# A change to a kernel

A Trainium2 kernel in raw Bass. Each change is traced through the code before it is run; then its result is given, and at the end why.

## The inputs

From the reference program:

~~~python
D_MODEL = 1024
BATCH = 1
SEQ = 512
DEPTH = 2
GRID_W = 64
CTX_LEN = 256
HEAD_DIM = 64
MIX_WIDTH = D_MODEL
ATT_WIDTH = MIX_WIDTH // 2
RET_WIDTH = MIX_WIDTH // 4
FOURIER_WIDTH = MIX_WIDTH - ATT_WIDTH - RET_WIDTH
ATT_Q_HEADS = ATT_WIDTH // HEAD_DIM
ATT_KV_HEADS = ATT_Q_HEADS // 4
ATT_GROUP = ATT_Q_HEADS // ATT_KV_HEADS
KV_WIDTH = ATT_KV_HEADS * HEAD_DIM
WINDOW = 128
BLOCK = 128
RET_HEADS = RET_WIDTH // HEAD_DIM
RET_CHUNK = 128
FOURIER_GROUPS = 4
FOURIER_DIM = FOURIER_WIDTH // FOURIER_GROUPS
PROJ_SIZES = (ATT_WIDTH, KV_WIDTH, KV_WIDTH, RET_WIDTH, RET_WIDTH, RET_WIDTH, RET_WIDTH, RET_WIDTH, FOURIER_WIDTH)
PROJ_WIDTH = ATT_WIDTH + 2 * KV_WIDTH + 5 * RET_WIDTH + FOURIER_WIDTH
D_FF = 4 * D_MODEL
N_MOD = 6
ROPE_BASE = 10000.0
EPS = 1e-6
NEG_INF = -1e30
kernel_name = 'hybrid_parallel_heads_dit_block'
_drawn_inputs = setup_inputs
def setup_inputs(seed: int = 0) -> dict:
    key = jax.random.key(seed)
    ks = jax.random.split(key, 20)
    f32 = jnp.float32
    def nrm(k, shape, scale):
        return jax.random.normal(k, shape, f32) * scale
    base_logit = jnp.asarray(np.log(2.0 ** (5 + np.arange(RET_HEADS)) - 1.0), f32)
    return {
        'x': nrm(ks[0], (BATCH, SEQ, D_MODEL), 1.0),
        'c': nrm(ks[1], (BATCH, D_MODEL), 1.0),
        'ctx': nrm(ks[2], (BATCH, CTX_LEN, D_MODEL), 1.0),
        'c_ctx': nrm(ks[3], (D_MODEL,), 1.0),
        'w_mod': nrm(ks[4], (DEPTH, D_MODEL, N_MOD * D_MODEL), 0.5 * D_MODEL ** -0.5),
        'b_mod': nrm(ks[5], (DEPTH, N_MOD * D_MODEL), 0.01),
        'norm1_g': 1.0 + nrm(ks[6], (DEPTH, D_MODEL), 0.01),
        'norm2_g': 1.0 + nrm(ks[7], (DEPTH, D_MODEL), 0.01),
        'w_in': nrm(ks[8], (DEPTH, D_MODEL, PROJ_WIDTH), D_MODEL ** -0.5),
        'w_out': nrm(ks[9], (DEPTH, MIX_WIDTH, D_MODEL), MIX_WIDTH ** -0.5),
        'q_norm_g': 1.0 + nrm(ks[10], (DEPTH, HEAD_DIM), 0.01),
        'k_norm_g': 1.0 + nrm(ks[11], (DEPTH, HEAD_DIM), 0.01),
        'attn_sink': nrm(ks[12], (DEPTH, ATT_Q_HEADS), 0.5),
        'ret_decay_logit': base_logit[None, None, :] + nrm(ks[13], (DEPTH, 2, RET_HEADS), 0.1),
        'ret_gn_g': 1.0 + nrm(ks[14], (DEPTH, RET_WIDTH), 0.01),
        'fourier_w': nrm(ks[15], (DEPTH, FOURIER_GROUPS, FOURIER_DIM, FOURIER_DIM), FOURIER_DIM ** -0.5),
        'w_ff1': nrm(ks[16], (DEPTH, D_MODEL, D_FF), D_MODEL ** -0.5),
        'w_ff2': nrm(ks[17], (DEPTH, D_FF, D_MODEL), D_FF ** -0.5),
    }
def setup_inputs(seed=0):
    import zlib
    import numpy as np
    out = dict(_drawn_inputs(seed))
    spreads = {}
    factors = {'norm1_g': 8.0,
     'norm2_g': 8.0,
     'q_norm_g': 8.0,
     'k_norm_g': 8.0,
     'attn_sink': 8.0,
     'ret_gn_g': 8.0}
    for name, (base, spread) in spreads.items():
        noise = np.random.default_rng([zlib.crc32(name.encode()), seed]).standard_normal(out[name].shape)
        drawn = base * np.exp(spread * noise) if base else spread * noise
        out[name] = jnp.asarray(drawn.astype(out[name].dtype))
    for name, factor in factors.items():
        out[name] = (out[name] * factor).astype(out[name].dtype)
    return out
~~~

## The kernel

This version passes the check below. Parts that the changes do not touch are left out, as marked.

~~~python
import concourse.bass as bass
from concourse import mybir
from contextlib import ExitStack
P = 128
D, DEPTH, LAT, CTX = 1024, 2, 512, 256
KT = D // P
NT, NL = (LAT + CTX) // P, LAT // P
COLS = LAT + CTX
HD = 64
FL, FC = LAT // 2 + 1, CTX // 2 + 1
GROUPS = [(0, 512), (512, 512), (1024, 512), (1536, 512), (2048, 256)]
DFF = 4096
CHUNK = 4
NCHUNK = DFF // P // CHUNK
UE = 1024
UP, UO, UF = 18, 8, 64
TAIL = 12
BASE = [0, UP + UO + UF + TAIL]
# ... lines 19 to 25 stand in the diff
WARM = 8
T_ID, T_ROPE = 0, 128
T_TMP = T_ROPE + NL * 256
TMP_DPOS, TMP_DNEG, TMP_MPOS, TMP_MNEG, TMP_C, TMP_S, TMP_IDX, TMP_XI = 0, 128, 256, 384, 512, 640, 768, 772
TMP_W = TMP_XI + 2 * P
T_MASK = T_TMP + TMP_W
TABLE = T_MASK + 2 * 5 * P
def proj_tiles(layer):
    out = []
    for g, (_, n) in enumerate(GROUPS):
        for t in range(NT):
            if layer == DEPTH - 1 and t >= NL and g in (0, 3, 4):
                continue
            out.append((g, t, 256 if (layer == DEPTH - 1 and t >= NL and g == 1) else n))
    return out
def build(nc, a):
# ... lines 42 to 46 left out
    def overlay(*plans):
        got = []
        for n, plan in enumerate(plans):
            inner = ExitStack()
            target = stack if n == len(plans) - 1 else inner
            got.append([target.enter_context(nc.sbuf_tensor(*p)) for p in plan])
            inner.close()
        return got
    X = sb("X", [P, KT, COLS])
    (rs,), (Ahi, Alo) = overlay(
        [("ret_scratch", [P, 24, 512], fp32)],
        [("Ahi", [P, KT, COLS], f32r), ("Alo", [P, KT, COLS], f32r)])
    (Xin, rows, modst), (Zc,), (Pb, PTs, AO, klk, modat, matt, kh), (Hhi, Hlo, tmpt), (Shi, Slo), (Pq, Pk, Pr, Pg, Pu) = overlay(
        [("Xin", [P, NT, D], fp32), ("rows", [P, 2, P], fp32),
         ("modst", [P, NST, UE], fp32)],
        [("Zc", [P, 2, 2, CTX], fp32)],
        [("Pb", [P, 2, 640], fp32), ("PTs", [P, 2, 640], fp32), ("AO", [P, 512], fp32), ("klk", [P, NT, 512], f32r),
         ("modat", [P, NSA, UE], fp32), ("matt", [P, 2, 2, MCH], fp32), ("kh", [P, 2, COLS], f32r)],
        [("Hhi", [P, 2, CHUNK, COLS], f32r), ("Hlo", [P, 2, CHUNK, COLS], f32r), ("tmpt", [P, 1536], fp32)],
        [("Shi", [P, STASH, UE], f32r), ("Slo", [P, STASH, UE], f32r)],
        [("Pq", [P, NT, 512], fp32), ("Pk", [P, NT, 512], fp32), ("Pr", [P, NT, 512], fp32),
         ("Pg", [P, NT, 512], fp32), ("Pu", [P, NT, 256], fp32)])
    PG = [Pq, Pk, Pr, Pg, Pu]
    (Tb, Ab, sqb, _, macc), (outs,), (_, _, scr), (_, _, masks), (qT, kT, rqT, rkT) = overlay(
        [("Tb", [P, 2, COLS], fp32), ("Ab", [P, 2, COLS], fp32), ("sqb", [P, 2, COLS], fp32), ("skip_scr", [P, COLS], fp32),
         ("macc", [P, 2, 512], fp32)],
        [("outs", [P, NL, D], fp32)],
        [("skip_q", [P, 4, COLS], fp32), ("skip_k", [P, COLS], fp32), ("scr", [P, 3, 512], fp32)],
        [("skip_qT", [P, 4, COLS], fp32), ("skip_kT", [P, COLS], fp32), ("masks", [P, 2, 5 * P], fp32)],
        [("qT", [P, 4, COLS], fp32), ("kT", [P, COLS], fp32), ("rqT", [P, 2, COLS], fp32), ("rkT", [P, 2, COLS], fp32)])
    raw = sb("raw", [P, 2, UE])
    (qs,), (W3,), (modraw,) = overlay([("qs", [P, 2, 2, 4, P], f32r)], [("W3", [P, 2, UE], f32r)], [("modraw", [P, 2, UE], fp32)])
    Whi = sb("Whi", [P, 2, UE], f32r)
    Wlo = sb("Wlo", [P, 2, UE], f32r)
    raw3 = macc[:, :, :].rearrange("p a b -> p (a b)")
    raws = [raw[:, 0, :], raw[:, 1, :], raw3]
    whis = [Whi[:, 0, :], Whi[:, 1, :], W3[:, 0, :]]
    wlos = [Wlo[:, 0, :], Wlo[:, 1, :], W3[:, 1, :]]
# ... lines 85 to 87 left out
    warm = sb("warm", [P, 1])
# ... lines 89 to 109 left out
    ssq = sb("ssq", [P, NT, 10])
# ... lines 111 to 117 left out
    epst = sb("epst", [P, 1])
# ... lines 119 to 124 left out
    ps6, ps7 = pb("ps6", 512), pb("ps7", 512)
    tokbank = [psA[:, 0:512], psA[:, 512:1024], psB[:, 0:512], psB[:, 512:1024], psS[:, 0:512], psS[:, 512:1024]]
    names = """consts_in late_in xa_in xb_in third_hi third_lo mid_step dft_in row_copied row_turned tmp_in stored rows_T par_ready csil_ready mod_pe mod_first mod_used mod_step modp_ready mod_red mod_evac xT_ready x_ready
        stat_sq stat_done sq_sum rt_sqrt rstd_ready rb_ready dve a_full a_hi a_lo_even a_lo_odd hi_done lo_done unit_done proj_ready p_ready qk_var qk_sqrt
        q_ready k_ready rq_ready rk_ready tr_ready tr_evac za_evac zb_evac zc_evac y_ready y_hi y_lo
# ... lines 130 to 136 stand in the diff
    modat_in = [stack.enter_context(nc.semaphore(f"modat_in{i}")) for i in range(NSA)]
    modst_in = [stack.enter_context(nc.semaphore(f"modst_in{i}")) for i in range(NST)]
    evac_index, n = {}, 0
    for l in range(DEPTH):
        for g, t, _ in proj_tiles(l):
# ... lines 142 to 144 left out
    CW = [COLS, LAT]
    LATENT, CONTEXT, BOTH = (0, LAT), (LAT, COLS), (0, COLS)
# ... lines 147 to 149 left out
    LIN_FF = [16, LIN[1] + 8]
    RES = [0, 88]
    RES_FF = [16, RES[1] + 8]
    HID = [0, 36]
# ... lines 154 to 168 left out
    ITEMS = []
# ... lines 170 to 209 left out
    def kl_at(g):
        return klk[:, 3 * g:3 * g + 3, 256:512]
    NST_E = 2 * (NT - 1)
    Q_TR = [TR_FIRST[l] + TT[l] + 3 for l in range(DEPTH)]
    def norm_at(j):
        return (Tb, Ab)[j // 2 % 2][:, j % 2, :]
    OUT_PARTS = ((0, 3), (3, 6), (6, 7), (7, 8))
# ... lines 217 to 223 stand in the diff
        return S[a_lo_name(j)], 4 * n + j // 2 + 1
    TAIL0 = UP + UO + 64
    THIRD = BASE[1] + UP + UO + 2
    def in_tail(u):
        return TAIL0 <= u < BASE[1]
# ... lines 229 to 275 left out
    def _(sp):
        def w_load(u, slot, dst, src, first):
            if not first:
                sp.wait_ge(S["lo_done"], (slot_before(u) if isinstance(u, int) else u - 2) + 1)
            sp.dma_start(dst, src).then_inc(raw_in[slot], 16)
# ... lines 281 to 285 left out
        r2 = lambda slot: raw[:, slot, :].rearrange("p (k n) -> p k n", k=2)
# ... lines 287 to 290 left out
        def proj_src(l, u):
            g, part = u // 4, u % 4
            c0, n = GROUPS[g]
            k = 2 if n == 512 else 4
            v = a["w_in"][l].rearrange("(k p) n -> p k n", p=P)
            return v[:, part * k:(part + 1) * k, c0:c0 + n]
# ... lines 297 to 300 left out
        def tmp_load(l):
# ... lines 302 to 304 left out
            sp.dma_start(tmpt[:, 0:TMP_W], a["table"][:, T_TMP:T_MASK]).then_inc(S["tmp_in"], 16)
# ... lines 306 to 310 left out
        sp.dma_start(rows[0:96, 0, :], a["b_mod"].rearrange("l (t p) -> (l t) p", p=P)).then_inc(con, 16)
        for i, nme in enumerate(("norm1_g", "norm2_g")):
            sp.dma_start(rows[16 * i:16 * i + 16, 1, :], a[nme].rearrange("l (t p) -> (l t) p", p=P)).then_inc(con, 16)
        sp.dma_start(rows[32:40, 1, :], a["c"].rearrange("o (t p) -> (o t) p", p=P)).then_inc(con, 16)
        sp.dma_start(rows[40:48, 1, :], a["c_ctx"].rearrange("(t p) -> t p", p=P)).then_inc(con, 16)
        def first_mod(i):
            if i >= NST:
                before = i - NST
                sp.wait_ge(S[("mod_first", "mod_pe")[before % 2]], before // 2 + 1)
            w = 8 * (1 - i % 2) + i // 2
            sp.dma_start(modst[:, i % NST, :].rearrange("p (k n) -> p k n", k=2), mod_src(0, w // 4, w % 4)).then_inc(modst_in[i % NST], 16)
        def x_load(half, sem):
            for t in range(NT):
                rows_ = a["x"][0, t * P:(t + 1) * P] if t < NL else a["ctx"][0, (t - NL) * P:(t - NL + 1) * P]
                sp.dma_start(Xin[:, t, half * 512:half * 512 + 512], rows_[:, half * 512:half * 512 + 512]).then_inc(S[sem], 16)
        for i in range(16):
            first_mod(i)
            if i == 2:
# ... lines 329 to 336 stand in the diff
        sp.dma_start(dlog[:, :, :], a["ret_decay_logit"].rearrange("l a h -> l (a h)").partition_broadcast(P)).then_inc(late_, 16)
        tmp_load(0)
        def beside(w):
            m_load(w, w % 2, m2(w % 2), mod_src(0, w // 4, w % 4))
        def amid(i):
# ... lines 342 to 345 left out
            sp.dma_start(modat[:, i % NSA, :].rearrange("p (k n) -> p k n", k=2), mod_src(0, 7 + i // 4, i % 4)).then_inc(modat_in[i % NSA], 16)
# ... lines 347 to 349 left out
        for l in range(DEPTH):
            u0 = BASE[l]
            for u in range(UP):
                dst = (r2 if u < 16 else r4)((u0 + u) % 2)
                if u0 + u >= 2:
                    w_load(u0 + u, (u0 + u) % 2, dst, proj_src(l, u), False)
# ... lines 356 to 370 left out
            for u in range(2, UO):
                if u == 3:
                    sp.wait_ge(S["xq_ready"], 2 * (l * NT + TT[l]))
                    sp.wait_ge(S["sc_ready"], l * NT + TT[l])
                    for i in (0, 1):
                        sp.dma_start(masks[:, i, :], a["table"][:, T_MASK + i * 5 * P:T_MASK + (i + 1) * 5 * P]).then_inc(S[("mask_even", "mask_odd")[i]], 16)
# ... lines 377 to 389 left out
            def half(c, mod):
# ... lines 391 to 421 left out
            for i, (w, c, k) in enumerate(last):
                u = uf + 60 + i
                x = raws[slot_of(u)]
                if u == TAIL0:
                    sp.wait_ge(S["mod_evac"], 24)
# ... lines 427 to 430 left out
        for m0, m1 in OUT_PARTS:
            sp.wait_ge(S["out_a"], m1)
            sp.dma_start(a["out"][0].rearrange("(t p) d -> p t d", p=P)[:, :, m0 * P:m1 * P], outs[:, :, m0 * P:m1 * P]).then_inc(S["stored"], 16)
        sp.wait_ge(S["stored"], 16 * len(OUT_PARTS))
    @blk.gpsimd
    def _(pool):
        nc.gpsimd.memset(WCS[:, :, :, :], 0.0).then_inc(S["pool_init"], 1)
        nc.gpsimd.memset(ones[:, :], 1.0).then_inc(S["pool_init"], 1)
        nc.gpsimd.memset(epst[:, :], EPS).then_inc(S["pool_init"], 1)
        nc.gpsimd.memset(SD[:, :, :, :, :], 0.0).then_inc(S["sd_zero"], 1)
        def low_parts(u0, u1):
            with pool.Fori(u0 // 2, u1 // 2) as i:
                for s in range(2):
                    pool.wait_ge(S["hi_done"], i * 2 + s + 1)
                    nc.gpsimd.tensor_tensor(Wlo[:, s, :], raw[:, s, :], Whi[:, s, :], ALU.subtract).then_inc(S["lo_done"], 1)
        def low_part(u):
            pool.wait_ge(S["hi_done"], u + 1)
            nc.gpsimd.tensor_tensor(Wlo[:, u % 2, :], raw[:, u % 2, :], Whi[:, u % 2, :], ALU.subtract).then_inc(S["lo_done"], 1)
        steps = [0, 0]
        def rotate(v, t, ready, out_sem):
# ... lines 451 to 461 left out
            nc.gpsimd.tensor_tensor(v, tmp[:, 0:256], tmp[:, 256:512], ALU.add).then_inc(out_sem, 1)
        def norm(n):
            c0, c1 = NORMS[n][2]
            for j in range(1, KT, 2):
                pool.wait_ge(S["a_hi"], 8 * n + j + 1)
                nc.gpsimd.tensor_tensor(Alo[:, j, c0:c1], norm_at(j)[:, c0:c1], Ahi[:, j, c0:c1], ALU.subtract).then_inc(S["a_lo_odd"], 1)
        def mid(i):
# ... lines 469 to 472 left out
            x = [src[:, kk * MCH:(kk + 1) * MCH].unsqueeze(1).to_broadcast([P, 2, MCH]) for kk in range(2)]
            col = [csil[:, 2 * part + kk, :].unsqueeze(2).to_broadcast([P, 2, MCH]) for kk in range(2)]
            steps[1] += 1
            nc.gpsimd.tensor_tensor(acc if part == 0 else macc[:, :, :], x[0], col[0], ALU.mult).then_inc(S["mid_step"], 1)
            pool.wait_ge(S["mid_step"], steps[1])
            if part:
                steps[1] += 1
                nc.gpsimd.tensor_tensor(acc, acc, macc[:, :, :], ALU.add).then_inc(S["mid_step"], 1)
                pool.wait_ge(S["mid_step"], steps[1])
            nc.gpsimd.tensor_tensor(macc[:, :, :], x[1], col[1], ALU.mult).then_inc(S["mod_step"], 3)
            pool.wait_ge(S["mod_step"], wd * 3 + 3)
            nc.gpsimd.tensor_tensor(acc, acc, macc[:, :, :], ALU.add).then_inc(S["mod_used"], 1)
        def low_stash(i):
            if i == 0:
                pool.wait_ge(S["mod_used"], MID + 8 - MOD0)
            if i == NSA:
                pool.wait_ge(S["modp_ready"], 7)
# ... lines 490 to 495 stand in the diff
                norm(0)
                low_parts(2, 10)
                pool.wait_ge(S["late_in"], 48)
                for i in range(8):
# ... lines 500 to 502 left out
                    rotate(Pk[:, i % 4, 256:512] if i < 4 else Pr[:, i % 4, 0:256], i % 4, evac_index[0, 1 if i < 4 else 2, i % 4],
# ... lines 504 to 508 left out
            pool.wait_ge(S["unit_done"], UP * (l + 1))
# ... lines 510 to 534 left out
            nc.gpsimd.memset(klk[:, :, 256:512].bitcast(fp32), 0.0).then_inc(S["kl_zero"], 1)
            pool.wait_ge(S["kl_zero"], l + 1)
            for g in range(2):
# ... lines 538 to 541 left out
                nc.gpsimd.tensor_tensor(kl_at(g)[q], thirds(kT[q, :]), thirds(kh[q, g, :]), ALU.subtract).then_inc(S["kl_ready"], 1)
            pool.wait_ge(S["kl_ready"], 2 * l + 2)
            for t in range(TT[l]):
# ... lines 545 to 554 left out
                nc.gpsimd.tensor_tensor(sum_at(t), cent_at(t)[:, 0:256], cent_at(t)[:, 256:512], ALU.add).then_inc(S["ro_ready"], 1)
            uf = BASE[l] + UP + UO
            if l == 0:
# ... lines 558 to 568 left out
                for u in range(uf + 60, BASE[1] + 2):
                    pool.wait_ge(S["hi_done"], u + 1)
                    i = slot_of(u)
                    nc.gpsimd.tensor_tensor(wlos[i], raws[i], whis[i], ALU.subtract).then_inc(S["lo_done"], 1)
            else:
# ... lines 574 to 577 left out
                pool.wait_ge(S["hi_done"], THIRD + 1)
                nc.gpsimd.memset(spare[:, 0:1], 0.0).then_inc(S["lo_done"], 1)
# ... lines 580 to 583 left out
    def _(act):
        def hi(slot, round_, sem, value):
# ... lines 586 to 588 left out
            nc.scalar.activation(whis[slot], raws[slot], ACT.Copy).then_inc(S["hi_done"], 1)
        def hi_static(u):
            if u < UNITS:
                sem, value = unit_through(slot_before(u)) if u >= 2 else (None, 0)
                if u == TAIL0:
                    sem, value = "mod_used", MOD1 + 48 - MOD0
                hi(slot_of(u), raw_count(u) - 1, sem, value)
        act_count = [0]
        def link(ins):
            ins.then_inc(S["act"], 1)
            act_count[0] += 1
            act.wait_ge(S["act"], act_count[0])
        def hi_stash(i):
# ... lines 602 to 606 left out
            nc.scalar.activation(Shi[:, i, :], raw[:, u % 2, :], ACT.Copy).then_inc(S["hi_done"], 1)
        def stat_squares(n, m, ready, value):
# ... lines 609 to 614 left out
            nc.scalar.activation(sqb[:, m % 2, c0:c1], X[:, m, c0:c1], ACT.Square).then_inc(S["stat_sq"], 1)
        def norm_root(n):
            t0, t1 = NORMS[n][2][0] // P, NORMS[n][2][1] // P
            act.wait_ge(S["stat_done"], n + 1)
            sums = psS[:, t0:t1] if n else ssq[:, :, 0]
            nc.scalar.activation(rstd[:, 0, t0:t1], sums, ACT.Sqrt, scale=1.0 / D, bias=epst[:, 0:1]).then_inc(S["rt_sqrt"], 1)
        def norm_hi(n, k):
# ... lines 622 to 627 left out
            last.then_inc(S["a_hi"], 1)
# ... lines 629 to 632 left out
        def prep(l):
            act.wait_ge(S["prep_lg"], 4 * l + 1)
            link(nc.scalar.activation(lgt[:, 1, 0:8], lgt[:, 0, 0:8], ACT.Exp, scale=-1.0))
            nc.scalar.activation(lgt[:, 2, 0:8], lgt[:, 1, 0:8], ACT.Ln, bias=1.0).then_inc(S["prep_e"], 1)
        def qk_root(l):
            act.wait_ge(S["qk_var"], l + 1)
            nc.scalar.activation(srt[:, :, :], ssq[:, :, :], ACT.Sqrt).then_inc(S["qk_sqrt"], 1)
        def prep_tables(l):
# ... lines 641 to 643 left out
            for d in range(2):
                dist = tmpt[:, (TMP_DPOS, TMP_DNEG)[d]:(TMP_DPOS, TMP_DNEG)[d] + P]
                for h in range(4):
                    nc.scalar.activation(decay[:, d, HPOS[h], :], dist, ACT.Exp, scale=lgt[:, 3, 4 * d + h:4 * d + h + 1]).then_inc(S["prep_act"], 1)
                nc.scalar.activation(ZE[:, d, :], lg[:, 4 * d:4 * d + 4], ACT.Exp, scale=tmpt[:, TMP_IDX + d:TMP_IDX + d + 1]).then_inc(S["prep_act"], 1)
                for q in range(2):
# ... lines 650 to 692 stand in the diff
                if last_of_group:
                    g = u // 4
                    if g == 4:
                        act.wait_ge(S["prep_dm"], 2 * l + 2)
                    for j, (gg, t, w) in enumerate(tiles):
                        if gg != g:
                            continue
                        sem, value = proj_signal(l, g, t)
                        act.wait_ge(S[sem], value)
                        dst, src = PG[g][:, t, 0:w], tokbank[t][:, 0:w]
# ... lines 703 to 708 left out
                        else:
                            nc.scalar.activation(dst, src, ACT.Silu if g == 3 else ACT.Copy).then_inc(S["p_ready"], 1)
# ... lines 711 to 736 left out
            def key_hi(g):
                for half_ in range(2):
                    nc.scalar.activation(kh[64 * half_:64 * half_ + 64, g, :], kT[64 * g:64 * g + 64, :], ACT.Copy).then_inc(S["kq_hi"], 1)
# ... lines 740 to 745 left out
            if l == 0:
                act.wait_ge(S["mod_used"], DFT_FIRST[0] + NL + 1 - MOD0)
                for s in range(2):
                    zc = psS[:, s * 512:(s + 1) * 512].rearrange("p (a b) -> p a b", a=2)
                    nc.scalar.activation(Zc[:, s, :, 0:FC], zc[:, :, 0:FC], ACT.Copy)
                    nc.scalar.activation(Zc[:, s, :, FC:CTX], zc[:, :, CTX - FC:0:-1], ACT.Copy, scale=1.0 - 2 * s).then_inc(S["zc_evac"], 1)
            key_hi(1)
            def query_hi(b):
                if b >= 2:
                    act.wait_ge(S["s_ready"], ITEM_FIRST[l] + 8 * (b - 1))
                for g in range(2):
                    q = slice(64 * g, 64 * g + 64)
                    nc.scalar.activation(qs[q, b % 2, g, :, :], qT[q, :, b * P:(b + 1) * P], ACT.Copy).then_inc(S["qb_hi"], 1)
            n_items = 8 * TT[l]
            if l == 0:
                act.wait_ge(S["y_ready"], 1)
                nc.scalar.activation(Ahi[:, 6:8, LAT:COLS], psB[:, 0:512].rearrange("p (a b) -> p a b", a=2), ACT.Copy).then_inc(S["y_hi"], 1)
            query_hi(0)
            def y_high(c):
                act.wait_ge(S["y_ready"], 2 * l + 2 + c)
                nc.scalar.activation(Ahi[:, 6 + c, 0:LAT], psS[:, c * 512:c * 512 + 512], ACT.Copy).then_inc(S["y_hi"], 1)
            def retention(s):
                if 1 <= s < TT[l] + 1:
# ... lines 769 to 772 left out
                    nc.scalar.activation(sq_at(t), psS[:, (t % 2) * 512:(t % 2) * 512 + 512], ACT.Square, scale=HD ** -0.5).then_inc(S["g_sq"], 1)
                    act.wait_ge(S["g_var"], r + 1)
                    nc.scalar.activation(gst[:, t % 3, 2, :], gst[:, t % 3, 1, :], ACT.Sqrt, bias=epst[:, 0:1]).then_inc(S["g_sqrt"], 1)
                if 3 <= s < TT[l] + 3:
                    t, r = s - 3, l * NT + s - 3
                    act.wait_ge(S["rT_ready"], r + 1)
                    nc.scalar.activation(Ahi[:, 4:6, t * P:(t + 1) * P], (ps6, ps7)[t % 2][:, 0:256].rearrange("p (a b) -> p a b", a=2), ACT.Copy).then_inc(S["rT_hi"], 1)
            def attention(s):
                if 2 <= s < n_items + 2:
# ... lines 782 to 786 left out
                    nc.scalar.activation(PTs[:, it % 2, 0:w], psS[:, 0:w], ACT.Copy).then_inc(S["pt_evac"], 1)
                if s < n_items:
                    it = ITEM_FIRST[l] + s
                    _, b, h, k = ITEMS[it]
# ... lines 791 to 795 left out
                    nc.scalar.activation(Pb[:, it % 2, 0:w], pair[it % 2][:, 0:w], ACT.Exp, bias=nm[:, q, h:h + 1],
                                         scale=-1.0, accum_out=den[:, q, h:h + 1]).then_inc(S["s_exp"], 1)
# ... lines 798 to 802 left out
                if s >= 12 and (s - 12) % 8 == 0 and (s - 12) // 8 < TT[l]:
                    b = (s - 12) // 8
                    act.wait_ge(S["aoT_ready"], l * NT + b + 1)
                    nc.scalar.activation(Ahi[:, 0:4, b * P:(b + 1) * P], (ps6, ps7)[b % 2][:, :].rearrange("p (a b) -> p a b", a=4), ACT.Copy).then_inc(S["aoT_hi"], 1)
# ... lines 807 to 816 left out
            def relu(f, hpar, p, k, value, span, at=0, later=False):
                c0, c1 = span
                act.wait_ge(S["lin_ready"], value)
                nc.scalar.activation(Tb[:, k % 2, c0:c1], pair[p][:, at + c0:at + c1], ACT.Relu).then_inc(S["relu_done"], 1)
                if not later:
                    hidden_hi(f, hpar, k, span)
            def hidden_hi(f, hpar, k, span):
                c0, c1 = span
                act.wait_ge(S["h_full"], f + 1)
                nc.scalar.activation(Hhi[:, hpar, k, c0:c1], Ab[:, k % 2, c0:c1], ACT.Copy).then_inc(S["h_hi"], 1)
            first, lin, hid = (0, CW[l]) if l else LATENT, LIN_FF[l], HID[l]
# ... lines 828 to 877 left out
            def half(c, par):
# ... lines 879 to 914 left out
    def _(dve):
        V = nc.vector
        counts = {"rq_ready": NL, "rk_ready": NL}
        def link(ins, sem="dve"):
            counts[sem] = counts.get(sem, 0) + 1
            ins.then_inc(S[sem], 1)
            dve.wait_ge(S[sem], counts[sem])
        def bc(ap, axis, shape):
            return ap.unsqueeze(axis).to_broadcast(shape)
        def mod_op(used, w, wd, part, src, acc, kk, s):
# ... lines 925 to 934 left out
            else:
                ins = V.scalar_tensor_tensor(out=acc[:, s, :], in0=src[:, kk * MCH:(kk + 1) * MCH], scalar=col,
# ... lines 937 to 942 left out
        def mod_unit_lat(used, w, wd, part, src, acc):
# ... lines 944 to 946 left out
            else:
                dve.wait_ge(used, w)
                ins = V.scalar_tensor_tensor(out=acc[:, 0, :], in0=src[:, 0:MCH], scalar=col[:, 0], in1=acc[:, 0, :], op0=ALU.mult, op1=ALU.add)
# ... lines 950 to 953 left out
        def mod_reduce(l, chunk, g, streams=2, banks=(ps6[:, :], ps7[:, :])):
            dve.wait_ge(S["modp_ready"], g + 1)
            for s in range(streams):
                V.tensor_reduce(modT[:, l, bass.ds(chunk * 4, 4), s], banks[s].rearrange("p (t k) -> p t k", t=4),
                                axis=AX, op=ALU.add).then_inc(S["mod_red"], 3 - streams)
            dve.wait_ge(S["mod_red"], g * 2 + 2)
            V.tensor_tensor(modT[:, l, bass.ds(chunk * 4, 4), 0:streams], modT[:, l, bass.ds(chunk * 4, 4), 0:streams],
                            bc(bmodT[:, l, bass.ds(chunk * 4, 4)], 2, [P, 4, streams]), ALU.add).then_inc(S["mod_evac"], 1)
# ... lines 962 to 969 left out
        def norm_low(n, j):
            l, k, span = NORMS[n]
            dve.wait_ge(S["a_hi"], 8 * n + j + 1)
# ... lines 973 to 976 left out
        def norm_full(n, j):
# ... lines 978 to 980 left out
            if j >= 4 and j % 2:
                dve.wait_ge(*a_lo(n, j - 4))
# ... lines 983 to 997 left out
        def sq_add(n, m):
# ... lines 999 to 1002 left out
            V.tensor_tensor(sq_sums[:, c0:c1], sqb[:, 0, c0:c1] if m == 1 else sq_sums[:, c0:c1], sqb[:, m % 2, c0:c1], ALU.add).then_inc(S["sq_sum"], 1)
# ... lines 1004 to 1035 left out
        dve.wait_ge(S["pool_init"], 3)
        dve.wait_ge(S["rows_T"], 2)
        link(V.tensor_copy(bmodT[:, :, :].rearrange("p a b -> p (a b)"), ps7[:, 0:96]), "par_ready")
        link(V.tensor_copy(parT[:, :], ps7[:, 96:144]), "par_ready")
        dve.wait_ge(S["csil_ready"], 1)
        maccs = [macc[:, :, :], Tb[:, :, 0:MCH]]
        def start(i):
            dve.wait_ge(modst_in[2 * i % NST], 16 * (2 * i // NST + 1))
            mod_unit(S["mod_first"], i, i, i % 4, modst[:, 2 * i % NST, :], (macc[:, :, :], Ab[:, :, 0:MCH])[i // 4])
        def shifts(c):
            dve.wait_ge(S["row_turned"], c + 1)
            V.tensor_tensor(modT[:, 0, 4 * c:4 * c + 4, :], psS[:, 512 * c:512 * c + 8].rearrange("p (t s) -> p t s", t=4),
                            bc(bmodT[:, 0, 4 * c:4 * c + 4], 2, [P, 4, 2]), ALU.add).then_inc(S["mod_evac"], 1)
        for i in range(6):
            start(i)
        mod_reduce(0, 2, 0)
        shifts(0)
        start(6)
        norm_root(0)
# ... lines 1055 to 1063 stand in the diff
        gain(0, 0, 4, 8)
        for j in range(2, KT):
            norm_full(0, j)
        dve.wait_ge(S["late_in"], 48)
        link(V.tensor_scalar(nsink[:, :, :], sinkb[:, :, :], -1.0, None, ALU.mult))
        def resid(l, chunk, m, p, value, span):
            dve.wait_ge(S["lin_ready"], value)
            for c0, c1, s in columns_of(span):
                last = V.scalar_tensor_tensor(out=X[:, m, c0:c1], in0=pair[p][:, c0:c1], scalar=modT[:, l, 8 * chunk + m, s:s + 1],
                                              in1=X[:, m, c0:c1], op0=ALU.mult, op1=ALU.add)
# ... lines 1074 to 1078 left out
        for l in range(DEPTH):
# ... lines 1080 to 1082 left out
            def rotate(v, nh, C, Sn, r, out_sem):
# ... lines 1084 to 1092 left out
                link(V.tensor_tensor(v, scr[:, 1, 0:n], scr[:, 2, 0:n], ALU.add), out_sem)
# ... lines 1094 to 1109 left out
            def qk(t):
                for v, nh, c0, i, sem in ((Pq[:, t, :], 8, 0, 0, "q_ready"), (Pk[:, t, 0:P], 2, 8, 1, "k_ready")):
# ... lines 1112 to 1117 left out
                    else:
                        link(V.tensor_tensor(v3, v3, bc(qkg[:, i, :], 1, [P, nh, HD]), ALU.mult), sem)
# ... lines 1120 to 1138 left out
            for u in range(2, UP):
                if l == 0:
                    if u in (8, 12, 16):
                        mod_reduce(0, u // 4 + 2, u // 4)
                    if u == 4:
                        dve.wait_ge(*a_lo(0, KT - 1))
# ... lines 1145 to 1169 left out
            def y_low(c):
                dve.wait_ge(S["y_hi"], 2 * l + 2 + c)
                V.tensor_tensor(Alo[:, 6 + c, 0:LAT], psS[:, c * 512:c * 512 + 512], Ahi[:, 6 + c, 0:LAT], ALU.subtract).then_inc(S["y_lo"], 1)
            def y_context():
                dve.wait_ge(S["y_hi"], 1)
                V.tensor_tensor(Alo[:, 6:8, LAT:COLS], psB[:, 0:512].rearrange("p (a b) -> p a b", a=2), Ahi[:, 6:8, LAT:COLS], ALU.subtract).then_inc(S["y_lo"], 1)
            def query_lo(b, g):
                dve.wait_ge(S["qb_hi"], 2 * (l * NT + b) + g + 1)
                q, across = slice(64 * g, 64 * g + 64), slice(64 - 64 * g, 128 - 64 * g)
                V.tensor_tensor(qs[across, b % 2, g, :, :], qT[q, :, b * P:(b + 1) * P], qs[q, b % 2, g, :, :], ALU.subtract).then_inc(S["qb_lo"], 1)
            n_items = 8 * TT[l]
            def retention(s):
# ... lines 1182 to 1193 left out
                if 1 <= s < TT[l] + 1:
# ... lines 1195 to 1200 left out
                    V.tensor_tensor(cent_at(t), psS[:, (t % 2) * 512:(t % 2) * 512 + 512], Pg[:, t, :], ALU.mult).then_inc(S["g_cent"], 1)
# ... lines 1202 to 1212 left out
            def attention(s):
# ... lines 1214 to 1223 left out
                if s < n_items:
                    it = ITEM_FIRST[l] + s
                    _, b, h, k = ITEMS[it]
# ... lines 1227 to 1230 left out
                    V.tensor_tensor_reduce(out=pair[it % 2][:, 0:w], in0=pair[it % 2][:, 0:w], in1=mask_of(b), scale=-HD ** -0.5,
                                           scalar=nsink[:, l, h:h + 1], op0=ALU.add, op1=ALU.min,
                                           accum_out=nm[:, b % 2, h:h + 1]).then_inc(S["s_max"], 1)
# ... lines 1234 to 1309 left out
            def half(c, par, streams, span=(0, CW[l])):
# ... lines 1311 to 1342 left out
            if l == 0:
# ... lines 1344 to 1349 left out
                dve.wait_ge(S["mod_evac"], 24)
# ... lines 1351 to 1379 left out
    def _(pe):
        mm = nc.tensor.matmul
# ... lines 1382 to 1392 left out
        def token_sums(n, squares, first, last_):
            ts = token_tiles(n)
# ... lines 1395 to 1402 left out
        def stats_last(n):
            pe.wait_ge(S["stat_sq"], 8 * n)
            token_sums(n, sqb[:, 1], False, True).then_inc(S["stat_done"], 1)
# ... lines 1406 to 1408 left out
        def spread(n):
            pe.wait_ge(S["rstd_ready"], n + 1)
            for t in token_tiles(n):
                last = tr(ps6[:, t * P:(t + 1) * P] if t < NL else ps7[:, (t - NL) * P:(t - NL + 1) * P], rstd[:, 1, t:t + 1].to_broadcast([P, P]))
            last.then_inc(S["rb_ready"], 1)
# ... lines 1414 to 1430 left out
        tr(ps7[:, 0:96], rows[0:96, 0, :], 96).then_inc(S["rows_T"], 1)
        tr(ps7[:, 96:144], rows[0:48, 1, :], 48).then_inc(S["rows_T"], 1)
        pe.wait_ge(S["csil_ready"], 1)
        maccs = [macc[:, :, :], Tb[:, :, 0:MCH]]
        def first_mod(i):
            c, part, slot = i // 4, i % 4, (2 * i + 1) % NST
            pe.wait_ge(modst_in[slot], 16 * ((2 * i + 1) // NST + 1))
# ... lines 1438 to 1441 left out
        def turn_row(c):
            pe.wait_ge(S["row_copied"], c + 1)
            for t in range(4):
                last = tr(psS[:, 512 * c + 2 * t:512 * c + 2 * t + 2], mod_row[:, t * P:(t + 1) * P], 2)
            last.then_inc(S["row_turned"], 1)
        def x_turn(m):
            if m == 0:
                pe.wait_ge(S["xa_in"], 16 * NT)
            if m == 4:
                pe.wait_ge(S["xb_in"], 16 * NT)
            if m >= 2:
                pe.wait_ge(S["x_ready"], m - 1)
            for t in range(NT):
                last = tr(pair[m % 2][:, t * P:(t + 1) * P], Xin[:, t, m * P:(m + 1) * P])
            last.then_inc(S["xT_ready"], 1)
        for i in range(4):
            first_mod(i)
            x_turn(2 * i)
            x_turn(2 * i + 1)
# ... lines 1461 to 1469 stand in the diff
        for l in range(DEPTH):
            u0, uf = BASE[l], BASE[l] + UP + UO
# ... lines 1472 to 1478 stand in the diff
                part = u % 4
                parts = 4 if n == 512 else 2
                uu = u0 + u
# ... lines 1482 to 1489 stand in the diff
                        stats(4)
                    if part == 0 and g > 0:
                        prev = max(gg for gg, tt, _ in tiles if tt == t and gg < g) if any(tt == t and gg < g for gg, tt, _ in tiles) else None
                        if prev is not None:
                            pe.wait_ge(S["p_ready"], evac_index[l, prev, t])
                    for kk in range(nk):
                        k = part * nk + kk
                        if t == 0 and g == 0:
                            pe.wait_ge(*a_lo(3 * l, k))
                        if l and t == NL and g == 1:
                            pe.wait_ge(*a_lo(4, k))
# ... lines 1501 to 1504 left out
                        ah, al = Ahi[:, k, t * P:(t + 1) * P], Alo[:, k, t * P:(t + 1) * P]
                        wh, wl = Whi[:, uu % 2, cs], Wlo[:, uu % 2, cs]
                        first, fin = part == 0 and kk == 0, part == parts - 1 and kk == nk - 1
                        out = tokbank[t][:, 0:w]
                        mm(out, ah, wh, start=first, stop=False)
                        mm(out, ah, wl, start=False, stop=False)
                        last = mm(out, al, wh, start=False, stop=fin)
                    if t == here[-1][0]:
                        last.then_inc(S["unit_done"], 1)
# ... lines 1514 to 1519 left out
                for c in ([u // 4 + 3] if l == 0 and u in (7, 11, 15) else []):
                    pe.wait_ge(S["prep_wd"], 2)
                    pe.wait_ge(S["mod_evac"], c)
                    mod_sums(S["mod_used"], 4 * c + 3 - MOD0, 4 * c - 5, maccs[c % 2])
            pe.wait_ge(S["p_ready"], max(v for (ll, _, _), v in evac_index.items() if ll == l))
# ... lines 1525 to 1558 left out
            if l == 0:
                pe.wait_ge(S["mod_evac"], 7)
# ... lines 1561 to 1638 left out
            def attention(s):
# ... lines 1640 to 1642 left out
                if s < n_items:
                    it = ITEM_FIRST[l] + s
                    _, b, h, k = ITEMS[it]
# ... lines 1646 to 1677 left out
                if 3 <= s < n_items + 3:
                    it = ITEM_FIRST[l] + s - 3
                    _, b, h, k = ITEMS[it]
# ... lines 1681 to 1703 left out
            def tile(dst, weights, offs, hi_, lo_, span, opens=True, closes=True):
                for c0, c1, _ in reversed(columns_of(span)):
                    for i, off in enumerate(offs):
                        wh, wl = weights[0][:, off:off + P], weights[1][:, off:off + P]
                        first, fin = opens and i == 0, closes and i == len(offs) - 1
# ... lines 1709 to 1806 left out
            def half(c, par, streams, span=rows_all):
# ... lines 1808 to 1897 left out
    before, after = np.where(k >= q, 0.0, -1e30), np.where(k <= q, 0.0, -1e30)
# ... lines 1899 to 1949 left out
~~~

## The check

Each version is built for the chip and then run in the instruction-level simulator with its race detector on. The run must end, and the outputs must be finite and agree with the reference within bounds. A version can fail by a data race, a semaphore race, a deadlock, NaN or inf, wrong values, a read of memory that it has not written, or a refusal by the build. The simulator fills memory that was never written with NaN and refuses most reads of bytes that still belong to an earlier tile. The race detector takes semaphore waits and drains, with what follows from them, as order. Queue order serves between TensorE's matmuls and transposes, except in the row-tile case below; on another engine it does not order a compute instruction's write after an earlier compute instruction's read, whatever the distance. It also counts as data races, when nothing orders them, two engines on one PSUM bank and 32-partition quadrant, reads included; two matmuls from different row tiles of one tiling mode into one bank and quadrant; and two Pool instructions in which different Q7 cores both read or both write the same 16 partitions, the cores being counted from each operand's start partition. A wait on an engine's compute instruction covers its earlier compute instructions. Most reads of SBUF or PSUM bytes last written under another tensor's name are refused, padding included.

## Change 1, to the kernel above

~~~diff
--- before.py
+++ after.py
@@ -19,7 +19,7 @@
 UNITS = 2 * (UP + UO + UF) + TAIL
 NMOD = 48
 MCH = 512
-NST = 5
+NST = 7
 NSA = 4
 STASH = 6
 EPS = 1e-6
@@ -130,7 +130,7 @@
         kz_ready kv_ready st_ready sc_ready md_ready sd_zero xq_ready gg_ready rot_step ret_ready g_cent g_sq g_gate g_var g_sqrt g_inv v_sum v_ready ro_ready rT_ready rT_hi rT_lo
         kq_hi kl_ready kl_zero qb_hi qb_lo s_ready s_max s_exp pt_ready pt_evac pv_ready es_in es_out ao_ready aoT_ready aoT_hi aoT_lo
         lin_ready relu_done h_full h_hi h_lo resid_done prep_lg prep_e prep_act prep_w prep_wd prep_dm out_T out_a
-        act pool_init mask_even mask_odd""".split()
+        act x_squared pool_init mask_even mask_odd""".split()
     S = {n: stack.enter_context(nc.semaphore(n)) for n in names}
     raw_in = [stack.enter_context(nc.semaphore(f"raw_in{i}")) for i in range(3)]
     mod_in = [stack.enter_context(nc.semaphore(f"mod_in{i}")) for i in range(2)]
@@ -217,7 +217,7 @@
     out_banks = [psS[:, 0:512], psS[:, 512:1024], ps6[:, :], ps7[:, :]]
     sq_sums = Ab[:, 0, :]
     sq_flat = sqb[:, :, :].rearrange("p a b -> p (a b)")
-    sq_junk, mod_row = sq_flat[:, 0:D], sq_flat[0:2, D:D + MCH]
+    sq_junk, mod_row = sq_flat[:, 0:D // 2], sq_flat[0:2, D:D + MCH]
     def a_lo_name(j):
         return ("a_lo_even", "a_lo_odd")[j % 2]
     def a_lo(n, j):
@@ -329,8 +329,8 @@
                 x_load(0, "xa_in")
             if i == 4:
                 x_load(1, "xb_in")
-            if i in (11, 13):
-                w_load(i // 2 - 5, i // 2 - 5, r2(i // 2 - 5), proj_src(0, i // 2 - 5), True)
+        for u in range(2):
+            w_load(u, u, r2(u), proj_src(0, u), True)
         late_ = S["late_in"]
         sp.dma_start(rope[:, :, :, :].rearrange("p a b c -> p (a b c)"), a["table"][:, T_ROPE:T_TMP]).then_inc(late_, 16)
         sp.dma_start(sinkb[:, :, :], a["attn_sink"].partition_broadcast(P)).then_inc(late_, 16)
@@ -490,6 +490,9 @@
             u = UP + 2 + i
             pool.wait_ge(S["hi_done"], u + 1)
             nc.gpsimd.tensor_tensor(Slo[:, i, :], raw[:, u % 2, :], Shi[:, i, :], ALU.subtract).then_inc(S["lo_done"], 1)
+        pool.wait_ge(S["x_squared"], 2 * NT)
+        nc.gpsimd.tensor_tensor(ssq[:, :, 0:1], ssq[:, :, 0:1], ssq[:, :, 1:2], ALU.add).then_inc(S["stat_done"], 1)
+        pool.wait_ge(*a_lo(0, 0))
         low_parts(0, 2)
         for l in range(DEPTH):
             if l == 0:
@@ -650,43 +653,51 @@
                     nc.scalar.activation(XQ[:, d, q, :], tmpt[:, TMP_XI + d * P:TMP_XI + (d + 1) * P], ACT.Exp, scale=lgp[:, d, q:q + 1]).then_inc(S["prep_act"], 1)
             nc.scalar.activation(CD[:, :, :], lgp[:, :, :], ACT.Exp, scale=float(P)).then_inc(S["prep_act"], 1)
         act.wait_ge(S["pool_init"], 3)
-        nc.scalar.activation(warm[:, :], epst[:, :], ACT.Silu)
+        link(nc.scalar.activation(warm[:, :], epst[:, :], ACT.Silu))
         act.wait_ge(S["par_ready"], 2)
         nc.scalar.activation(csil[:, :, :], parT[:, 32:48].rearrange("p (s k) -> p k s", s=2), ACT.Silu).then_inc(S["csil_ready"], 1)
+        link(nc.scalar.activation(warm[:, :], epst[:, :], ACT.Sqrt))
         def x_copy(m):
             act.wait_ge(S["xT_ready"], m + 1)
             nc.scalar.activation(X[:, m, :], pair[m % 2][:, 0:COLS], ACT.Copy).then_inc(S["x_ready"], 1)
-        def x_square(t):
+        def x_square(t, half):
             if t == 0:
-                act.wait_ge(S["xa_in"], 16 * NT)
-                act.wait_ge(S["xb_in"], 16 * NT)
-            link(nc.scalar.activation(sq_junk, Xin[:, t, :], ACT.Square, accum_out=ssq[:, t, 0:1]))
+                act.wait_ge(S[("xa_in", "xb_in")[half]], 16 * NT)
+            nc.scalar.activation(sq_junk, Xin[:, t, half * 512:half * 512 + 512], ACT.Square, accum_out=ssq[:, t, half:half + 1]).then_inc(S["x_squared"], 1)
+            act.wait_ge(S["x_squared"], half * NT + t + 1)
         def row_copy(c):
             act.wait_ge(S["mod_pe"], 4 * c + 4)
             if c:
                 act.wait_ge(S["row_turned"], c)
             nc.scalar.activation(mod_row, psS[0:2, 512 * c:512 * c + 512], ACT.Copy).then_inc(S["row_copied"], 1)
-        for m in range(5):
+        for m in range(2):
             x_copy(m)
-        x_square(0)
+        for t in range(2):
+            x_square(t, 0)
+        for m in range(2, 4):
+            x_copy(m)
+        for t in range(2, NT):
+            x_square(t, 0)
+        x_copy(4)
+        x_square(0, 1)
         x_copy(5)
-        x_square(1)
+        x_square(1, 1)
         row_copy(0)
         x_copy(6)
-        x_square(2)
+        x_square(2, 1)
         x_copy(7)
         for t in (3, 4, 5):
-            x_square(t)
-        nc.scalar.activation(warm[:, :], epst[:, :], ACT.Sqrt).then_inc(S["stat_done"], 1)
+            x_square(t, 1)
         norm_root(0)
+        row_copy(1)
         hi_static(0)
-        hi_static(1)
-        row_copy(1)
         for l in range(DEPTH):
             u0, uf = BASE[l], BASE[l] + UP + UO
             if l == 0:
                 for k in range(KT):
                     norm_hi(0, k)
+                    if k == 1:
+                        hi_static(1)
             tiles = proj_tiles(l)
             for u in range(UP):
                 last_of_group = (u % 4 == 3) if u < 16 else (u == 17)
@@ -1055,9 +1066,9 @@
         start(7)
         dve.wait_ge(S["mod_evac"], 2)
         gain(0, 0, 0, 4)
-        shifts(1)
         dve.wait_ge(S["x_ready"], KT)
         norm_full(0, 0)
+        shifts(1)
         norm_full(0, 1)
         mod_reduce(0, 3, 1, 2, (psS[:, 0:512], psS[:, 512:1024]))
         dve.wait_ge(S["mod_evac"], 4)
@@ -1461,9 +1472,10 @@
         turn_row(0)
         mod_sums(S["mod_first"], 3, 3, macc)
         for i in range(4, 8):
+            if i == 7:
+                pe.wait_ge(S["mod_evac"], 2)
+                spread(0)
             first_mod(i)
-        pe.wait_ge(S["mod_evac"], 2)
-        spread(0)
         turn_row(1)
         pe.wait_ge(S["mod_evac"], 3)
         mod_sums(S["mod_first"], 7, 7, Ab, 2, (psS[:, 0:512], psS[:, 512:1024]))
@@ -1472,7 +1484,33 @@
             tiles = proj_tiles(l)
             if l:
                 pe.wait_ge(S["prep_wd"], 4)
+            def first_unit():
+                ts = range(NT)
+                def products(k, x, w, t, first=False):
+                    c = (Ahi, Alo)[x][:, k, t * P:(t + 1) * P]
+                    return mm(tokbank[t], c, (Whi, Wlo)[w][:, 0, k * 512:(k + 1) * 512], start=first, stop=False)
+                pe.wait_ge(S["hi_done"], 1)
+                pe.wait_ge(*a_lo(0, 0))
+                for t in ts:
+                    if t == NL:
+                        pe.wait_ge(S["mod_evac"], 4)
+                    products(0, 0, 0, t, True)
+                    products(0, 1, 0, t)
+                pe.wait_ge(S["lo_done"], 1)
+                for t in ts:
+                    products(0, 0, 1, t)
+                pe.wait_ge(S["a_hi"], 2)
+                for t in ts:
+                    products(1, 0, 0, t)
+                    products(1, 0, 1, t)
+                pe.wait_ge(*a_lo(0, 1))
+                for t in ts:
+                    last = products(1, 1, 0, t)
+                last.then_inc(S["unit_done"], 1)
             for u in range(UP):
+                if l == 0 and u == 0:
+                    first_unit()
+                    continue
                 g = u // 4
                 n = GROUPS[g][1]
                 nk = 2 if n == 512 else 4
@@ -1482,8 +1520,6 @@
                 pe.wait_ge(S["lo_done"], uu + 1)
                 here = [(t, w) for gg, t, w in tiles if gg == g]
                 for t, w in here:
-                    if l == 0 and u == 0 and t == NL:
-                        pe.wait_ge(S["mod_evac"], 4)
                     if l and u == 0 and t == 1:
                         pe.wait_ge(S["resid_done"], RES[1])
                     if l and u == 0 and t == 2:
~~~

### Trace

1. Hunks in order.
 - `NST = 7`: `modst`, the list `modst_in`, and slot arithmetic on SP, DVE and PE.
 - New semaphore `x_squared`.
 - `sq_junk` narrowed to 512 words of `sqb`; `mod_row` unchanged.
 - SP: the first two `w_load` calls go after all sixteen `first_mod` loads.
 - Pool: adds two `ssq` columns and raises `stat_done`, then waits on `a_lo(0, 0)`.
 - ACT: warm-ups linked, squares split in halves, `row_copy(1)` and `hi_static(1)` moved.
 - DVE: `shifts(1)` after `norm_full(0, 0)`.
 - PE: `spread(0)` before `first_mod(7)`; new `first_unit` on all six `tokbank` regions; old `mod_evac` wait moved into it.

2. Slot counting with NST=7. SP index i waits for index i-7 through `S[("mod_first", "mod_pe")[before % 2]], before // 2 + 1`. Index 7 waits `mod_first` 1, index 8 `mod_pe` 1, index 14 `mod_pe` 4, index 15 `mod_first` 5. DVE `start(6)` reads index 12, slot 5, at 16*(12//7+1)=32. PE `first_mod(6)` reads index 13, slot 6, at 32. PE `first_mod(7)` reads index 15, slot 1, at 48. Each agrees with the loads made into that slot (slot 1: 1, 8, 15). The ring itself is sound.

3. Does the larger ring fit its overlay? Per partition, `Xin` is 24576 bytes, `rows` 1024, `modst` 7*4096=28672: 54272 in all. The last plan, which holds the space, is 4*12288+6144=55296. It fits by 1024 bytes.

4. What do the new slots lie on? `modst` starts at 25600. Slot 5 is 46080..50176 and slot 6 is 50176..54272. The old ring ended at 46080. In the fourth plan `Hhi` and `Hlo` take 24576 each, so `tmpt` begins at 49152. `TMP_XI` = 772 and `TMP_W` = 1028 words, so the load `tmpt[:, 0:TMP_W]` writes 49152..53264. It covers the last 1024 bytes of slot 5 and the first 3088 bytes of slot 6. Before the change this overlap was absent.

5. Is `tmp_load(0)` ordered after the readers of those slots? It follows `first_mod(15)`, the two `w_load(..., True)` calls, which skip their wait, and the late loads. The largest printed waits on SP by then are `mod_first` 5 and `mod_pe` 4. They cover `start(4)` and `first_mod(3)`. The last reader of slot 5 is `start(6)`, which needs `mod_first` 7; the last reader of slot 6 is PE's `first_mod(6)`, which needs `mod_pe` 7. Neither follows. The DMA writes of indices 12 and 13 have no wait by SP either, and the Trainium skill's page on DMA says two DMAs through one engine or queue are not ordered; only the completion semaphore orders them. Three lines inside `tmp_load`, ahead of its load of `tmpt`, are left out. Unless they hold waits for layer 0, `tmpt` is written while `modst` is still to be read. The old layout gave them no `modst` reason to wait, and the diff leaves them alone.

6. Statistics. `x_square(t, half)` raises `x_squared` and waits `half * NT + t + 1`: 1..6, then 7..12, matching the issue order. Pool waits 12, then adds column 1 into column 0, both written by ACT. The operands are SBUF, legal for Pool. `stat_done` reaches 1 and ACT's `norm_root` reads `ssq[:, :, 0]` after it. `sq_junk` is words 0..511 and `mod_row` 1024..1535 of 1536, disjoint. This chain holds.

7. Could the moved `spread(0)` deadlock? It needs `mod_evac` 2 (`mod_reduce(0, 2, 0)` and `shifts(0)`, fed by PE work already issued) and `rstd_ready`. The latter needs DVE `norm_root(0)` after `start(6)`, and ACT's root, which needs only squares and `x_copy`. ACT's `row_copy(1)` waits `mod_pe` 8 after `norm_root(0)`, so there is no cycle. `spread(0)` overwrites `ps6` and `ps7`, whose earlier reader was `mod_reduce(0, 2, 0)`, covered by the `mod_evac` wait.

8. DVE: `norm_full(0, 0)` needs `spread` and X, neither dependent on `shifts(1)`. `shifts(1)` then waits `row_turned` 2; PE reaches `turn_row(1)` after `first_mod(7)`, and `start(7)` was issued earlier. ACT does `hi_static(0)`, `norm_hi(0, 0)`, `norm_hi(0, 1)`, then `hi_static(1)`. Pool needs `a_lo_even` 1 and then `hi_done` 1 and 2; its odd low part comes afterwards. The position of `norm_low(0, 0)` is in left-out lines, but its printed wait `a_hi` 1 depends on no Pool work after the new wait.

9. `first_unit`. The banks at t=0..3 were last read by `x_copy` or earlier; `a_lo(0, 0)` follows DVE's `x_ready` 8. At t=4 the wait `mod_evac` 4 follows the last `psS` reduction. Each bank gets one `start=True`, then products hi·hi, lo·hi, hi·lo for k=0 and k=1. Weights `k * 512` match `r2`. `a_hi` 2, `lo_done` 1 and `a_lo(0, 1)` guard the rest. The last product raises `unit_done` once, and PE completes matmuls in program order. `continue` skips left-out lines 1514 to 1519, whose effect at u=0 is unseen.

10. Other new overlaps of slots 5 and 6: `Pg` and `Pu` evacuations come after `row_copy(1)` and the whole norm, so the ring is finished by then. Only the loads of `tmp_load(0)` come early.

11. Weighing: ring counts, statistics and `first_unit` close. The `tmpt` write over slots 5 and 6 has no printed order against `start(6)` and `first_mod(6)`, nor against the loads of indices 12 and 13. The detector would report it whatever the timing, before a damaged value or foreign-name read matters. The forecast is a data race in SBUF, with doubt left by the hidden lines of `tmp_load`.

Verdict before the run: it fails with a data race (chance of passing: 27 in 100).

### Result

The version failed with a data race.

~~~text
RaceCondition: Single-core race (core 0)
WRITE(tmpt) without proper synchronization with prior op WRITE(modst) that updates modst_in5 to 32, but this WRITE only waited on modst_in5 >= 16. Both are SDMA packets (numbered per (queue, engine) ring, over the whole run, in the order their producers registered them): prior is packets on HWDGE queue of SP (qSPDynamicHW) engines 0,1,2,3,4,5,6,7,8,9,10,11,12,13,14,15 (#30 on engine 0); current is packets on HWDGE queue of SP (qSPDynamicHW) engines 0,1,2,3,4,5,6,7,8,9,10,11,12,13,14,15 (#42 on engine 0): same ring (engine 0), but no packet from #30 up to (not including) #42 carries DMB or WB,  [cut]
Prior Instruction I-88 :  SP DMACopy wait:S[mod_pe]>=3 out=[dt.float32@modst_set+5120:[[7168, 128], [512, 2], [1, 512]]] in=[dt.float32@in_w_mod_dram_set+3147264:[[6144, 128], [786432, 2], [1, 512]]] queue=qSPDynamicHW mode=Copy oob_is_err=True cce_op=AluOpType.bypass single_packet=False ant_dge_precooked=True  update:S[modst_in5]+=16
Current Instruction I-103 :  SP DMACopy out=[dt.float32@tmpt_set:[[1536, 128], [1, 1028]]] in=[dt.float32@in_table_dram_set+1152:[[3460, 128], [1, 1028]]] queue=qSPDynamicHW mode=Copy oob_is_err=True cce_op=AluOpType.bypass single_packet=False ant_dge_precooked=True  update:S[tmp_in]+=16
~~~

## Trying a fix

Step 5 found this fault: current I-103 is `tmp_load(0)`, and prior I-88 is the index-12 load that brings `modst_in5` to 32. SP must wait for the readers, `mod_first` 7 and `mod_pe` 7, before that call; the bracketed ring explanation is cut.

~~~diff
--- before.py
+++ after.py
@@ -336,4 +336,6 @@
         sp.dma_start(sinkb[:, :, :], a["attn_sink"].partition_broadcast(P)).then_inc(late_, 16)
         sp.dma_start(dlog[:, :, :], a["ret_decay_logit"].rearrange("l a h -> l (a h)").partition_broadcast(P)).then_inc(late_, 16)
+        sp.wait_ge(S["mod_first"], 7)
+        sp.wait_ge(S["mod_pe"], 7)
         tmp_load(0)
         def beside(w):
~~~

`start(6)` waits for index 12 to land and PE's `first_mod(6)` for index 13, so the two counts order both loads and their reads before the write of `tmpt`. No deadlock is seen: all sixteen modulation loads, both x halves, the first weights and the late loads are issued before the waits, and neither reader needs `tmpt`. The remaining risk is a second fault in `first_unit` or in left-out lines. Chance of passing: 82 in 100.

The patched version passed the check.

The pass confirms that the two counts order the table load after the loads and readers of slots 5 and 6, without a deadlock; the patched version was not run on a chip. The try took it that `start(6)` raises `mod_first` to 7 and PE's `first_mod(6)` raises `mod_pe` to 7; the lines with those increments are left out, and the waits of the other engines on these counts and the pass agree with it. The patch cures the fault. It gives up the overlap of the loads of `tmp_load(0)` with the modulation units up to `start(6)` and `first_mod(6)`. Ending the ring at or before byte 49152 would be another place to mend.

## Why change 1 failed

The deciding rule is in the Trainium skill's page on DMA: two writes through one engine and queue are not ordered, and only the completion semaphore orders them. With five slots the ring ended at 46080, below the start of `tmpt` at 49152, which protected the passing kernel. A chip is exposed too: writes may land in either order, and `start(6)` could read table words as modulation weights (not run).

The trace in hindsight. Steps 4 and 5 decided it: the byte ranges, then SP's waits reaching only `mod_first` 5 and `mod_pe` 4. Recounted, both hold, as do the slot counts of step 2. Step 5 also named the reported pair of writes. Step 7 says that ACT's root needs only squares and `x_copy`; it also needs `row_copy(0)`, earlier in ACT's queue, and Pool's add that raises `stat_done`, but neither makes a cycle. Step 10 is incomplete: `matt`, `kh`, `Hlo` and `Slo` also cover parts of slots 5 and 6; the pass of the patched version, which keeps seven slots, shows no race there. Step 5 rested on the unseen lines of `tmp_load`; the result settles that they did not order the table load after the second load of slot 5. Steps 8 and 9 leaned on left-out lines; the pass clears them for the simulator. A race over slot 6 and the races with the readers are likely in the failing version, but its message does not report them; the two added waits cover these as well.

To carry over. When a ring inside an overlay gains slots, add up its new end in bytes against each tensor of the sibling plans, and check that the first writes into the shared bytes, by DMA or by an engine, are ordered after the ring's last loads there and their readers.
